# A change to a kernel

A Trainium2 kernel in Tile. Each change is traced through the code before it is run; then its result is given, and at the end why.

## The inputs

From the reference program:

~~~python
D_MODEL = 1024
BATCH = 1
SEQ = 128
DEPTH = 2
DEC_BATCH = 1
DEC_SEQ = 1024
PAST_LEN = 128
GRID_W = 64
N_EVEN = (DEPTH + 1) // 2
N_ODD = DEPTH // 2
HEAD_DIM = 64
ATTN_WIDTH = D_MODEL // 2
N_Q_HEADS = ATTN_WIDTH // HEAD_DIM
N_KV_HEADS = N_Q_HEADS // 4
Q_PER_KV = N_Q_HEADS // N_KV_HEADS
KV_WIDTH = N_KV_HEADS * HEAD_DIM
CONV_WIDTH = D_MODEL - ATTN_WIDTH
WINDOW = 128
BLOCK = 128
ROPE_BASE = 10000.0
ROPE_FREQS = HEAD_DIM // 4
ATTN_SCALE = HEAD_DIM ** -0.5
NEG = -1e30
POOL_WIDTH = D_MODEL
POOL_SIZES = (2, 4, 8, 16)
N_POOL_GROUPS = len(POOL_SIZES)
POOL_GROUP = POOL_WIDTH // N_POOL_GROUPS
EPS = 1e-6
EVEN_SIZES = (CONV_WIDTH, CONV_WIDTH, CONV_WIDTH, CONV_WIDTH, ATTN_WIDTH, KV_WIDTH, KV_WIDTH, ATTN_WIDTH)
EVEN_IN = sum(EVEN_SIZES)
EVEN_SPLITS = tuple(int(s) for s in np.cumsum(EVEN_SIZES)[:-1])
ODD_IN = 2 * POOL_WIDTH
kernel_name = "hybrid_diffusion_prefix_conv_swa_pool_step"
_first_inputs = setup_inputs
_narrow_inputs = setup_inputs
~~~

The reference program's inputs, by name, type and shape:

~~~text
x_prompt: float32 [1, 128, 1024]
x_sample: float32 [1, 1024, 1024]
cache_k: float32 [1, 1, 128, 2, 64]
cache_v: float32 [1, 1, 128, 2, 64]
c: float32 [1, 1024]
c_ctx: float32 [1024]
ada_w_e: float32 [1, 1024, 3072]
ada_b_e: float32 [1, 3072]
norm_g_e: float32 [1, 1024]
w_in_e: float32 [1, 1024, 3328]
conv_w: float32 [1, 3, 512]
conv_b: float32 [1, 512]
q_norm_g: float32 [1, 64]
k_norm_g: float32 [1, 64]
sink: float32 [1, 8]
w_out_e: float32 [1, 1024, 1024]
ada_w_o: float32 [1, 1024, 3072]
ada_b_o: float32 [1, 3072]
norm_g_o: float32 [1, 1024]
w_in_o: float32 [1, 1024, 2048]
pool_w: float32 [1, 4, 256, 256]
pool_scale: float32 [1, 1024]
w_out_o: float32 [1, 1024, 1024]
~~~

## The kernel

This version passes the check below. Parts that the changes do not touch are left out, as marked.

~~~python
from contextlib import ExitStack
import numpy as np
import concourse.bass as bass
import concourse.tile as tile
from concourse import mybir
from concourse._compat import with_exitstack
F32 = mybir.dt.float32
F32R = mybir.dt.float32r
AF = mybir.ActivationFunctionType
ALU = mybir.AluOpType
AX = mybir.AxisListType
PSUM = bass.MemoryType.PSUM
DRAM = bass.MemoryType.DRAM
P = 128
D = 1024
KT = D // P
NT = 9
CH = 384
NCH = 3
TOK = NT * P
# ... lines 21 to 23 left out
R_BE, R_GE, R_BO, R_GO, R_CW, R_CB, R_PS, R_END = 0, 24, 32, 56, 64, 76, 80, 88
U0, U1, UW = 8, 152, 1184
def f32(ap):
    return ap.bitcast(F32)
class Clock:
    def __init__(self):
        self.t, self.q, self.every = 0, {}, []
    def later(self, k, fn):
        self.q.setdefault(self.t + k, []).append(fn)
    def at(self, t, fn):
        self.q.setdefault(t, []).append(fn)
    def tick(self):
        self.t += 1
        for fn in self.q.pop(self.t, ()):
            fn()
        for fn in self.every:
            fn(self.t)
    def drain(self):
        while self.q:
            self.tick()
@with_exitstack
def trunk(ctx, tc, i, o):
    nc = tc.nc
    ctx.enter_context(tc.manual_schedule())
    S = ctx.enter_context(tc.tile_pool(name="S", bufs=1))
    ps = ctx.enter_context(tc.tile_pool(name="ps", bufs=1, space=PSUM))
    dram = ctx.enter_context(tc.tile_pool(name="dram", bufs=1, space=DRAM))
    V, A, T, G, Q = nc.vector, nc.scalar, nc.tensor, nc.gpsimd, nc.sync
    ck = Clock()
    later, tick = ck.later, ck.tick
    def acc(n=512):
        return ps.tile([P, n], F32, tag="acc", bufs=2, name="acc")
    def ptr(shape, dt=F32):
        return ps.tile(shape, dt, tag="tr", bufs=3, name="tr")
    def psc(n=512):
        return ps.tile([P, n], F32, tag="sc", bufs=2, name="sc")
    def po():
        return ps.tile([P, 512], F32, tag="o", bufs=1, name="po")
    def tt():
        return S.tile([P, 1024], F32, tag="t", bufs=2, name="t")
    def raw():
        return S.tile([P, 1024], F32, tag="raw", bufs=2, name="raw")
    def half_tile():
        return S.tile([P, 512], F32, tag="sg", bufs=2, name="sg")
    def wide():
        return S.tile([P, TOK], F32, tag="wide", bufs=1, name="wide")
    def split(hi, lo, src, eng=V):
        A.copy(hi, src)
        eng.tensor_tensor(out=lo, in0=src, in1=f32(hi), op=ALU.subtract)
    ident = S.tile([P, P], F32, name="ident")
# ... lines 74 to 78 left out
    Lp = tc.tile_pool(name="L0", bufs=1, side="left")
    L = Lp.__enter__()
    rows = L.tile([P, P], F32, name="rows")
    crow = L.tile([16, P], F32, name="crow")
    colT = S.tile([P, R_END], F32, name="colT")
    bp1 = L.tile([P, 8], F32, name="bp1")
# ... lines 85 to 89 left out
    c4 = L.tile([P, KT, 4], F32R, name="c4")
    ss = S.tile([P, 16], F32, name="ss")
    rstd = S.tile([P, 16], F32, name="rstd")
    sh_e = L.tile([P, KT, 2], F32, name="sh_e")
    s1_e = L.tile([P, KT, 2], F32, name="s1_e")
# ... lines 95 to 99 left out
    def load_rows(dst, r0, src):
        Q.dma_start(out=dst[r0:r0 + src.shape[0], :], in_=src)
    def vec(name):
        return i[name].rearrange("a (k p) -> (a k) p", p=P)
    load_rows(crow, 0, i["c_ctx"].rearrange("(k p) -> k p", p=P))
    load_rows(crow, 8, vec("c"))
    Q.dma_start(out=ident, in_=i["k_ident"])
    xs_dram, xp_dram = i["x_sample"][0], i["x_prompt"][0]
    def x_rows(src_p, src_s, t):
        return src_p if t == 0 else src_s[(t - 1) * P:t * P, :]
    def rsqrt(r, sq, scale, n, eng=G):
        m = S.tile([P, 10], F32, tag="nm_", bufs=2, name="nm_")[:, :n]
        eng.tensor_scalar(out=m, in0=sq, scalar1=scale, scalar2=EPS, op0=ALU.mult, op1=ALU.add)
        A.activation(r, sq, AF.Sqrt, scale=scale, bias=epsc)
        V.reciprocal(out=r, in_=r)
        eng.tensor_tensor(out=m, in0=m, in1=r, op=ALU.mult)
        eng.tensor_tensor(out=m, in0=m, in1=r, op=ALU.mult)
        eng.tensor_scalar(out=m, in0=m, scalar1=-0.5, scalar2=1.5, op0=ALU.mult, op1=ALU.add)
        eng.tensor_tensor(out=r, in0=r, in1=m, op=ALU.mult)
    def preload(fn):
        A.activation(ss[:, 15:16], epsc, fn)
    class Stream:
        def __init__(self, srcs):
            self.srcs, self.n_f, self.n_s, self.raws, self.w = srcs, 0, 0, {}, {}
            self.limit = len(srcs)
        def fetch(self, upto):
            while self.n_f < min(upto, self.limit):
                r = raw()
                src = self.srcs[self.n_f]
                v = r.rearrange("p (a b) -> p a b", a=src.shape[1])
                Q.dma_start(out=v, in_=src)
                self.raws[self.n_f] = v
                self.n_f += 1
        def split(self, upto, pieces=1):
            while self.n_s < min(upto, self.limit):
                self.fetch(self.n_s + 1)
                r = self.raws.pop(self.n_s)
                wh = S.tile(list(r.shape), F32R, tag="hi", bufs=2, name="wh")
                wl = S.tile(list(r.shape), F32R, tag="lo", bufs=2, name="wl")
                n = KT // pieces
                for k in range(0, KT, n):
                    split(wh[:, k:k + n], wl[:, k:k + n], r[:, k:k + n], G)
                self.w[self.n_s] = (wh, wl)
                self.n_s += 1
                self.fetch(self.n_s + 2)
        def start(self, k):
            self.split(k + 1)
            return self.w.pop(k)
    def wsrc(w, c0, n=P):
        return w[:, c0:c0 + n].rearrange("(k p) c -> p k c", p=P)
    def mm3(p, kt, lh, ll, rh, rl, first, last):
        T.matmul(p, lh, rh, start=first, stop=False)
        T.matmul(p, lh, rl, start=False, stop=False)
        T.matmul(p, ll, rh, start=False, stop=last)
    def zchunk(w, c, hh, hl, done):
        wh, wl = w
        p = acc(CH)
        sl = slice(c * CH, (c + 1) * CH)
        for kt in range(KT):
            mm3(p, kt, wh[:, kt, :], wl[:, kt, :], hh[:, kt, sl], hl[:, kt, sl], kt == 0, kt == KT - 1)
            if kt == KT - 1:
                later(2, lambda: done(c, p))
            if kt % 2 == 1:
                tick()
    def ztile(st, job, hh, hl, done, chunks=range(NCH)):
        w = st.start(job)
        later(3, lambda: st.split(job + 2))
        for c in chunks:
            zchunk(w, c, hh, hl, done)
    win = i["w_in_e"][0]
    C_BG, C_CG, C_XS, C_GA, C_Q, C_GB = 0, 512, 1024, 1536, 2048, 2816
    even_jobs = [("cg", 0), ("xs", 0), ("bg", 0)] + [("ga", j) for j in range(4)]
    even_jobs += [(part, j) for j in range(1, 4) for part in ("bg", "cg", "xs")] + [("gb", j) for j in range(4)]
    c0_of = {"bg": C_BG, "cg": C_CG, "xs": C_XS, "ga": C_GA, "gb": C_GB}
    st_e = Stream([wsrc(win, c0_of[part] + j * P) for part, j in even_jobs])
    X0 = S.tile([P, 4, 1024], F32, tag="y", bufs=2, name="X0")
    X1 = S.tile([P, 4, 1024], F32, tag="y", bufs=2, name="X1")
    X8 = tt()
    xt = [X0[:, k] for k in range(4)] + [X1[:, k] for k in range(4)] + [X8]
    hh = S.tile([P, KT, TOK], F32R, tag="hh", bufs=1, name="hh")
    hl = S.tile([P, KT, TOK], F32R, tag="hl", bufs=1, name="hl")
# ... lines 181 to 195 stand in the diff
    load_rows(rows, R_GO, vec("norm_g_o"))
# ... lines 197 to 208 stand in the diff
    preload(AF.Sqrt)
    V.tensor_copy(identr, ident)
    V.tensor_copy(c4[:, :, 0:2], sc2.rearrange("p a k -> p k a"))
    V.tensor_tensor(out=c4[:, :, 2:4], in0=sc2.rearrange("p a k -> p k a"), in1=f32(c4[:, :, 0:2]), op=ALU.subtract)
    def small_cols():
        pr = po()
# ... lines 215 to 319 stand in the diff
    Q.dma_start(out=gains[:, 0, :], in_=i["q_norm_g"].to_broadcast([P, 64]))
    Q.dma_start(out=gains[:, 1, :], in_=i["k_norm_g"].to_broadcast([P, 64]))
    Q.dma_start(out=sinkb, in_=i["sink"].to_broadcast([P, 8]))
    V.tensor_scalar(out=nsink, in0=sinkb, scalar1=-1.0, scalar2=None, op0=ALU.mult)
    class AdaSums:
        def __init__(self, groups, get, bufs, get_s, rows=1):
            self.get, self.bufs, self.get_s, self.rows, self.loads, self.steps, self.aw = get, bufs, get_s, rows, [], [], {}
            for n, (src, third, half, bias, dst) in enumerate(groups):
                c0 = third * D + half * 512
                for kt in range(KT):
                    if kt % rows == 0:
                        self.loads.append((n, kt, src[kt * P:(kt + rows) * P, c0:c0 + 512].rearrange("(r p) c -> p r c", p=P)))
                    self.steps.append(lambda n=n, kt=kt: self.accum(n, kt))
                if bias is not None:
                    bias = bias[0:1, third * D + half * 512:third * D + half * 512 + 512]
                fin = lambda cond, half=half, dst=dst: self.fin(cond, half, dst)
                self.steps += [lambda bias=bias: (self.bias(bias), self.prep(0)), lambda: None, lambda: None,
                               lambda fin=fin: (fin(0), self.prep(1)), lambda: None, lambda: None, lambda fin=fin: fin(1)]
            self.n_l = 0
        def fetch(self, upto):
            while self.n_l < min(upto, len(self.loads)):
                n, kt, src = self.loads[self.n_l]
                w = self.get().rearrange("p (r c) -> p r c", c=512)
                Q.dma_start(out=w, in_=src)
                for r in range(self.rows):
                    self.aw[n, kt + r] = w[:, r]
                self.n_l += 1
        def accum(self, n, kt):
            self.fetch((n * KT + kt) // self.rows + 1)
            w = self.aw.pop((n, kt))
            if kt == 0:
                self.p = [psc(), psc()]
            for cond in range(2):
                c = sc2[:, cond, kt:kt + 1]
                if kt == 0:
                    V.tensor_scalar(out=self.p[cond], in0=w, scalar1=c, scalar2=None, op0=ALU.mult)
                else:
                    V.scalar_tensor_tensor(out=self.p[cond], in0=w, scalar=c, in1=self.p[cond], op0=ALU.mult, op1=ALU.add)
            self.fetch((n * KT + kt + 1) // self.rows + self.bufs)
        def bias(self, src):
            self.b = None
            if src is not None:
                self.b = half_tile()
                Q.dma_start(out=self.b[:1, :], in_=src)
        def prep(self, cond):
            self.s = self.get_s()
            split(self.s[:, 0, :], self.s[:, 1, :], self.p[cond])
        def fin(self, cond, half, dst):
            p = ptr([P, 512])
            for k in range(2):
                T.matmul(p[:2, :], onesr, self.s[:, k, :], start=(k == 0), stop=(k == 1))
            r = half_tile()
            if self.b is None:
                A.copy(r[:1, :], p[:1, :])
            else:
                V.tensor_tensor(out=r[:1, :], in0=p[:1, :], in1=self.b[:1, :], op=ALU.add)
            Q.dma_start(out=dst[cond:cond + 1, half * 512:(half + 1) * 512], in_=r[:1, :])
        def hold(self):
            self.bufs = 0
        def move(self, get, bufs):
            self.get = get
# ... lines 381 to 384 left out
        def pump(self):
            if self.steps:
                self.steps.pop(0)()
    sums = {k: dram.tile([2, D], F32, name="sum_" + k) for k in ("gate_e", "sh", "sc", "gate_o")}
    Lp = tc.tile_pool(name="L1", bufs=1, side="left")
    L = Lp.__enter__()
    Ap = tc.tile_pool(name="A1", bufs=1, side="right")
    ada_pool = Ap.__enter__()
    Rp = tc.tile_pool(name="R1", bufs=1, side="right")
    R = Rp.__enter__()
    def aw_in(pool, bufs):
        return lambda: pool.tile([P, 512], F32, tag="aw", bufs=bufs, name="aw")
    ada = AdaSums([(wae, 2, h, i["ada_b_e"], sums["gate_e"]) for h in range(2)]
                  + [(i["ada_w_o"][0], th, h, None, sums[k]) for th, k in ((0, "sh"), (1, "sc")) for h in range(2)],
                  aw_in(ada_pool, 2), 2, lambda: ada_pool.tile([P, 2, 512], F32R, tag="as", bufs=1, name="as"))
    wq_h = R.tile([P, KT, 512], F32R, name="wq_h")
    wq_l = R.tile([P, KT, 512], F32R, name="wq_l")
    wkv_h = L.tile([P, KT, 256], F32R, name="wkv_h")
    wkv_l = L.tile([P, KT, 256], F32R, name="wkv_l")
    L1 = tc.tile_pool(name="L1w", bufs=1, side="left")
    ada.move(aw_in(L1.__enter__(), 5), 5)
    yc = S.tile([P, 4, TOK], F32, tag="y", bufs=2, name="yc")
    qo = S.tile([P, NT, 4, P], F32, tag="y", bufs=2, name="qo")
    def load_cols(src, dst_h, dst_l, k0, nk, wait):
        r = tt()
# ... lines 410 to 452 stand in the diff
            A.activation(sg, sg if batched else z, AF.Silu)
            V.tensor_tensor(out=y, in0=y, in1=sg.rearrange("p (a b) -> p a b", b=P), op=ALU.mult)
        if not batched:
            fin(y, half_tile()[:, :CH])
            return
        if c == 0:
            cv["p"] = wide()
        p = cv["p"]
        A.copy(p[:, cs_(c)], z)
        if c == NCH - 1:
            later(1, lambda: fin(qo[:, :, ft, :], p))
    conv_parts = {"cg": conv_cg, "xs": conv_xs, "bg": conv_bg, "ga": conv_ga}
    def even_tile(n, batched=False):
        part, j = even_jobs[n]
        if part == "gb":
# ... lines 468 to 476 stand in the diff
    ck.every.append(pump_ada)
# ... lines 478 to 492 stand in the diff
    Lk = L1.__enter__()
    kn = Lk.tile([P, NT, P], F32, name="kn")
    vn = Lk.tile([P, NT, P], F32, name="vn")
    box = {}
    def load_rope():
        box["rope"] = S.tile([P, 2, NB, 64], F32, tag="wide", bufs=1, name="rope")
        Q.dma_start(out=box["rope"], in_=i["k_rope"])
    later(4, load_rope)
    def heads(ap):
        return ap.rearrange("p (h d) -> p h d", d=64)
    def qkv_tile(t):
        pq, pk = acc(), ptr([P, 256])
        sl = slice(t * P, (t + 1) * P)
        s10 = S.tile([P, 10], F32, tag="s10", bufs=2, name="s10")
        r10 = S.tile([P, 10], F32, tag="r10", bufs=2, name="r10")
        qn = Lk.tile([P, 640], F32, tag="qn", bufs=1, name="qn")
        q3 = heads(qn)
        qdst = qo[:, t].rearrange("p a b -> p (a b)")
        def e0():
            box["sq"] = tt()
            A.activation(box["sq"][:, 0:512], pq, AF.Square)
            V.tensor_tensor(out=q3[:, 0:8], in0=heads(pq), in1=gains[:, 0:1, :].to_broadcast([P, 8, 64]), op=ALU.mult)
        def e1():
            sq = box["sq"]
            A.activation(sq[:, 512:640], pk[:, 0:128], AF.Square)
            V.tensor_tensor(out=q3[:, 8:10], in0=heads(pk[:, 0:128]), in1=gains[:, 1:2, :].to_broadcast([P, 2, 64]), op=ALU.mult)
            A.copy(vn[:, t, :], pk[:, 128:256])
            V.reduce_sum(s10, heads(sq[:, :640]), axis=AX.X)
            rsqrt(r10, s10, 1.0 / 64, 10)
        def e2():
# ... lines 523 to 525 left out
            t2 = tt()
# ... lines 527 to 530 left out
            for f in range(2):
                V.tensor_tensor(out=r5[:, :, :, f, :], in0=q5[:, :, :, 1 - f, :], in1=sn[:, :, f, :].unsqueeze(1).to_broadcast([P, 10, 2, 16]), op=ALU.mult)
            V.tensor_tensor(out=q3, in0=q3, in1=rope[:, 0, t - 1, :].unsqueeze(1).to_broadcast([P, 10, 64]), op=ALU.mult)
            V.tensor_tensor(out=t2[:, :640], in0=qn, in1=t2[:, :640], op=ALU.add)
            box.setdefault("n", []).append(heads(t2[:, :640]))
        def e3():
            n = box["n"].pop(0)
            if t >= NT - 2:
                kdst = heads(kn[:, t, :]).unsqueeze(2) if t < NT - 1 else kds[2][:, 3]
                e = kdst.shape[2]
                V.tensor_tensor(out=heads(qdst), in0=n[:, 0:8], in1=r10[:, 0:8].unsqueeze(2).to_broadcast([P, 8, 64]), op=ALU.mult)
                V.tensor_tensor(out=kdst, in0=n[:, 8:10].unsqueeze(2).to_broadcast([P, 2, e, 64]),
                                in1=r10[:, 8:10].unsqueeze(2).unsqueeze(3).to_broadcast([P, 2, e, 64]), op=ALU.mult)
            for h in range(10 if t < NT - 2 else 0):
                dst = qdst[:, h * 64:(h + 1) * 64] if h < 8 else kn[:, t, (h - 8) * 64:(h - 7) * 64]
                A.activation(dst, n[:, h, :], AF.Copy, scale=r10[:, h:h + 1])
            if t == 0:
                Q.dma_start(out=o["new_cache_k"][0, 0].rearrange("t h d -> t (h d)"), in_=kn[:, 0, :])
                Q.dma_start(out=o["new_cache_v"][0, 0].rearrange("t h d -> t (h d)"), in_=vn[:, 0, :])
            if t in KD_AT:
                KD_AT[t]()
        for kt in range(KT):
            mm3(pq, kt, hh[:, kt, sl], hl[:, kt, sl], wq_h[:, kt, :], wq_l[:, kt, :], kt == 0, kt == KT - 1)
            if kt % 2 == 1:
                if kt == KT - 1:
                    later(2, e0)
                tick()
        for kt in range(KT):
            mm3(pk, kt, hh[:, kt, sl], hl[:, kt, sl], wkv_h[:, kt, :], wkv_l[:, kt, :], kt == 0, kt == KT - 1)
            if kt % 4 == 3:
# ... lines 561 to 564 left out
                tick()
    kds = []
    def kd_tile(get, srcs):
        kd = get().rearrange("p (b g e d) -> p b g e d", g=2, e=2, d=64)
        for b, src in srcs:
            for g in range(2):
                for e in range(2):
                    Q.dma_start(out=kd[:, b:b + src.shape[1], g, e, :], in_=src[:, :, g * 64:(g + 1) * 64])
        kds.append(kd)
    KD_AT = {0: lambda: kd_tile(half_tile, ((0, kn[:, 0:1, :]), (1, i["cache_k"][0].rearrange("b t h d -> t b (h d)")))),
# ... lines 575 to 581 left out
    def odd_cols():
        for n, key in enumerate(("sh", "sc")):
            for cond in range(2):
                Q.dma_start(out=cols_o[:, n, cond, :], in_=sums[key][cond].rearrange("(k p) -> p k", p=P))
    def odd_mod():
        sv, cvw = (cols_o[:, n].rearrange("p a k -> p k a") for n in range(2))
        bc = lambda r: colT[:, r:r + 8].unsqueeze(2).to_broadcast([P, KT, 2])
        V.tensor_tensor(out=sh_o, in0=sv, in1=bc(R_BO), op=ALU.add)
        V.tensor_tensor(out=s1_o, in0=cvw, in1=bc(R_BO + 8), op=ALU.add)
        V.scalar_tensor_tensor(out=s1_o, in0=s1_o, scalar=1.0, in1=bc(R_GO), op0=ALU.add, op1=ALU.mult)
# ... lines 592 to 599 left out
    kvc = half_tile()
    vc = kvc[:, 0:128]
    Q.dma_start(out=vc, in_=i["cache_v"][0, 0].rearrange("t h d -> t (h d)"))
# ... lines 603 to 605 left out
    def cols(s, c0):
        return kT[s][:, :, c0 * P:(c0 + 1) * P]
    def v_split(v0, nb, src):
        dst = vt[:, :, v0:v0 + nb]
        split(dst[:, :, :, 0, :], dst[:, :, :, 1, :], src.rearrange("p b (g d) -> p g b d", g=2))
    def kv_ends():
        p = ptr([P, 2, 2, P])
        for b in range(2):
            for g in range(2):
                T.transpose(p[:, b, g, :], kds[0][:, b, g].rearrange("p a b -> p (a b)"), ident)
        def place():
            split(cols(0, P_POS), cols(1, P_POS), p[:, 0])
            split(cols(0, C_POS[0]), cols(1, C_POS[0]), p[:, 1])
            for c in C_POS[1:]:
                A.copy(cols(0, c), f32(cols(0, C_POS[0])))
                V.tensor_copy(cols(1, c), f32(cols(1, C_POS[0])))
            v_split(9, 1, vn[:, 0:1, :])
            v_split(8, 1, vc.unsqueeze(1))
        later(1, place)
    def kv_half(half, g):
        p = ptr([P, 4, P])
        for b in range(4):
            T.transpose(p[:, b, :], kds[1 + half][:, b, g].rearrange("p a b -> p (a b)"), ident)
        def place():
            dst = [k[:, g, 6 * half * P:6 * (half + 1) * P].rearrange("p (a b) -> p a b", a=2)[:, :, 0:2 * P] for k in kT]
            split(*dst, p.rearrange("p (a c) b -> p a (c b)", a=2))
# ... lines 632 to 637 left out
    at = {}
    def segs(t):
# ... lines 640 to 646 left out
        c0 = col_of(n - 1)
        order = [8 if c in C_POS else c - c // 3 for c in range(c0, c0 + 4)]
        return c0, 4, order, 128
# ... lines 650 to 657 left out
    def att_qd(u):
# ... lines 659 to 661 left out
        split(qd[:, :, 0, :], qd[:, :, 1, :], src, G)
    def att_qT(u):
        p = ptr([P, 4, P], F32R)
        for h in range(4):
            T.transpose(p[:, h, :], ab["qd"][:, units.index(u) % 2, h].rearrange("p a b -> p (a b)"), identr)
        at[u, "pq"] = p
    def att_qc(u):
        qT = ab["qT"][:, units.index(u) % 2, :]
        A.copy(qT, f32(at.pop((u, "pq")).rearrange("p a b -> p (a b)")))
# ... lines 671 to 673 left out
    def att_sc(u, hs):
        t, g = u
        c0, n = segs(t)[:2]
        for h in hs:
            p = psc()
            for s in range(2):
                T.matmul(p[:, :n * P], at[u, "qT"][:, h * P:(h + 1) * P], kT[s][:, g, c0 * P:(c0 + n) * P], start=(s == 0), stop=(s == 1))
            at[u, "ps", h] = p
    def att_max(u, hs):
# ... lines 683 to 685 left out
        for h in hs:
            s = L.tile([P, 512], F32, tag="s", bufs=10, name="s")
            at[u, "s", h] = s
            V.tensor_tensor_reduce(out=s[:, :nk], in0=at.pop((u, "ps", h))[:, :nk], in1=mask[:, m0:m0 + nk],
                                   op0=ALU.add, op1=ALU.max, scale=1.0, scalar=-3e38, accum_out=at[u, "mx"][:, h:h + 1])
        hsl, gs = slice(hs[0], hs[-1] + 1), slice(4 * g + hs[0], 4 * g + hs[-1] + 1)
        V.scalar_tensor_tensor(out=at[u, "nm"][:, hsl], in0=at[u, "mx"][:, hsl], scalar=-0.125, in1=nsink[:, gs], op0=ALU.mult, op1=ALU.min)
    def att_exp(u, hs):
        nk = nkeys(u) * P
        for h in hs:
            s = at[u, "s", h][:, :nk]
            A.activation(s, s, AF.Exp, scale=0.125, bias=at[u, "nm"][:, h:h + 1], accum_out=at[u, "dn"][:, h:h + 1])
    def att_es(u):
        g = u[1]
        V.tensor_tensor(out=at[u, "es"], in0=at[u, "nm"], in1=sinkb[:, 4 * g:4 * g + 4], op=ALU.add)
    def att_ee(u):
        A.activation(at[u, "es"], at[u, "es"], AF.Exp)
    def att_den(u):
        V.tensor_tensor(out=at[u, "dn"], in0=at[u, "dn"], in1=at[u, "es"], op=ALU.add)
        V.reciprocal(out=at[u, "dn"], in_=at[u, "dn"])
    def att_p(u):
        nk = nkeys(u) * P
        for h in range(4):
            s = at[u, "s", h][:, :nk]
            G.tensor_scalar(out=s, in0=s, scalar1=at[u, "dn"][:, h:h + 1], scalar2=0.0, op0=ALU.mult, op1=ALU.add)
    def att_pT(u, kk):
        p = ptr([P, 4, P])
        for h in range(4):
            T.transpose(p[:, h, :], at[u, "s", h][:, kk * P:(kk + 1) * P], ident)
        at[u, "pp", kk] = p
    def att_pc(u, kk):
        pT = L.tile([P, 2, 512], F32R, tag="pT", bufs=3, name="pT")
        split(pT[:, 0, :], pT[:, 1, :], at.pop((u, "pp", kk)).rearrange("p a b -> p (a b)"))
        at[u, "pT", kk] = pT
    def att_av(u, kk):
        n = nkeys(u)
        if kk == 0:
            at[u, "o"] = po()
        v = vt[:, u[1], blocks(u)[kk]].rearrange("p a b -> p (a b)")
        pT = at.pop((u, "pT", kk))
        for s in range(2):
            T.matmul(at[u, "o"], v, pT[:, s, :], start=(kk == 0 and s == 0), stop=(kk == n - 1 and s == 1))
    def att_out(u):
        t, g = u
        tmp = L.tile([P, 2, P], F32, tag="om", bufs=1, name="om")
        p4 = at.pop((u, "o")).rearrange("p (f e q) -> p f e q", f=2, e=2)
        dst = qo[:, t, 2 * g:2 * g + 2, :]
        A.copy(tmp[0:64], p4[64:128, :, 0, :])
        A.copy(tmp[64:128], p4[0:64, :, 1, :])
        V.tensor_tensor(out=dst[0:64], in0=p4[0:64, :, 0, :], in1=tmp[0:64], op=ALU.add)
        V.tensor_tensor(out=dst[64:128], in0=p4[64:128, :, 1, :], in1=tmp[64:128], op=ALU.add)
    def plan_unit(u, t0):
        at_ = lambda k, f, *a: ck.at(t0 + k, lambda: f(u, *a))
# ... lines 739 to 752 left out
        for kk in range(n):
            at_(15 + kk, att_pT, kk)
            at_(16 + kk, att_pc, kk)
            at_(18 + kk, att_av, kk)
        at_(18 + n, att_out)
    def swap_L():
        nonlocal Lp, L
        L1.__exit__(None, None, None)
        Lp.__exit__(None, None, None)
        Lp = tc.tile_pool(name="L2", bufs=1, side="left")
        L = Lp.__enter__()
        att_bufs()
    t0 = ck.t + 10
    ck.at(t0, swap_L)
    def no_limit():
        st_e.limit = len(even_jobs)
        st_e.fetch(9)
    later(4, no_limit)
    later(7, lambda: st_e.split(9, 2))
    period = (9 * 12 + 14 - 26) / (len(units) - 1) - 0.4
    for n, u in enumerate(units):
        plan_unit(u, t0 + 1 + int(n * period))
# ... lines 775 to 777 left out
    def swap_pools(name):
        nonlocal Lp, Rp, L, R
        Lp.__exit__(None, None, None)
        Rp.__exit__(None, None, None)
        Lp = tc.tile_pool(name="L" + name, bufs=1, side="left")
        L = Lp.__enter__()
# ... lines 784 to 786 left out
    def plan_wo(src, t0, gap, wait, name):
        def open_():
            swap_pools(name)
            for half, pool in enumerate((L, R)):
                wo[half] = (pool.tile([P, KT, 512], F32R, name=f"woh{half}"), pool.tile([P, KT, 512], F32R, name=f"wol{half}"))
        ck.at(t0, open_)
        for n in range(8):
            half, k = divmod(n, 4)
            ck.at(t0 + gap * n, lambda half=half, k=k: load_cols(src[:, half * 512:(half + 1) * 512], *wo[half], 2 * k, 2, wait))
    def ysplit(parts):
        yh = S.tile([P, KT, P], F32R, tag="hi", bufs=2, name="yh")
        yl = S.tile([P, KT, P], F32R, tag="lo", bufs=2, name="yl")
        for k, src in enumerate(parts):
            split(yh[:, 4 * k:4 * k + 4, :], yl[:, 4 * k:4 * k + 4, :], src)
        return yh, yl
    def load_gate(cond, key, dst):
        Q.dma_start(out=dst, in_=sums[key][cond:cond + 1, :].to_broadcast([P, D]))
    def out_phase(src_x, parts, gates, after, tail=None):
        def load_x(t):
            x = raw()
            Q.dma_start(out=x, in_=src_x(t))
            return x
        nxt = [load_x(0), ysplit(parts(0))]
        for t in range(NT):
            x, (yh, yl) = nxt
            gate = gates[0 if t == 0 else 1]
            def prefetch(t=t):
                nxt[:] = [load_x(t + 1), ysplit(parts(t + 1))]
            if t + 1 < NT:
                later(4, prefetch)
            elif tail:
                later(4, tail)
            for c0, n in ((0, 512), (512, 512)) if tail or t + 1 < NT else ((0, 512), (512, 256), (768, 256)):
                p = acc(n)
                hs = slice(c0, c0 + n)
                def evac(p=p, hs=hs, x=x, gate=gate, t=t):
                    tm = half_tile()[:, :hs.stop - hs.start]
                    V.tensor_tensor(out=tm, in0=p, in1=gate[:, hs], op=ALU.mult)
                    V.tensor_tensor(out=x[:, hs], in0=x[:, hs], in1=tm, op=ALU.add)
                    after(t, hs, x)
                half, ws = c0 // 512, slice(c0 % 512, c0 % 512 + n)
                for kt in range(KT):
                    mm3(p, kt, yh[:, kt, :], yl[:, kt, :], wo[half][0][:, kt, ws], wo[half][1][:, kt, ws], kt == 0, kt == KT - 1)
                    if kt == KT - 1:
                        later(2, evac)
                    if kt % 2 == 1:
                        tick()
# ... lines 834 to 836 left out
    gate_p, gate_s = tt(), S.tile([P, D], F32, tag="wide", bufs=1, name="gate_s")
    load_gate(0, "gate_e", gate_p)
    load_gate(1, "gate_e", gate_s)
    y1d = dram.tile([TOK, D], F32, name="y1d")
    hh2 = S.tile([P, KT, TOK], F32R, tag="hh", bufs=1, name="hh2")
    hl2 = S.tile([P, KT, TOK], F32R, tag="hl", bufs=1, name="hl2")
    def even_after(t, hs, x):
        if hs.stop < D:
            return
        cond = 0 if t == 0 else 1
        sl = slice(t * P, (t + 1) * P)
        st = {}
        def norm():
            Q.dma_start(out=y1d[sl, :], in_=x)
            xn = tt()
            A.activation(xn, x, AF.Square, accum_out=ss[:, t:t + 1])
            rsqrt(rstd[:, t:t + 1], ss[:, t:t + 1], 1.0 / D, 1, V)
            V.tensor_scalar(out=xn, in0=x, scalar1=rstd[:, t:t + 1], scalar2=None, op0=ALU.mult)
            st["xn"] = xn
        def trans(q):
            p = ptr([P, 4, P])
            for k in range(4):
                T.transpose(p[:, k, :], st["xn"][:, (4 * q + k) * P:(4 * q + k + 1) * P], ident)
            st[q] = p
        def mod(q):
            if q == 0:
                st["h"] = tt()
            for k in range(4):
                kt = 4 * q + k
                A.activation(st["h"][:, kt * P:(kt + 1) * P], st[q][:, k, :], AF.Identity,
                             scale=s1_o[:, kt, cond:cond + 1], bias=sh_o[:, kt, cond:cond + 1])
        def fin():
            hv = st["h"].rearrange("p (k t) -> p k t", t=P)
            V.tensor_copy(hh2[:, :, sl], hv)
            V.tensor_tensor(out=hl2[:, :, sl], in0=hv, in1=f32(hh2[:, :, sl]), op=ALU.subtract)
# ... lines 872 to 878 left out
    order = list(range(KT - 1, -1, -1))
    st_o = Stream([wsrc(wio, k * P) for k in order] + [wsrc(wio, D + k * P) for k in order])
    st_o.limit = 1
    later(5, lambda: preload(AF.Sqrt))
    def st_o_first():
        st_o.fetch(1)
        later(3, lambda: st_o.split(1, 2))
    out_phase(lambda t: x_rows(xp_dram, xs_dram, t), lambda t: (yc[:, :, t * P:(t + 1) * P], qo[:, t]), (gate_p, gate_s), even_after, st_o_first)
    swap_pools("4")
    ada = AdaSums([(i["ada_w_o"][0], 2, h, i["ada_b_o"], sums["gate_o"]) for h in range(2)], tt, 1,
                  lambda: S.tile([P, 2, 512], F32R, tag="wide", bufs=1, name="as"), 2)
# ... lines 890 to 892 left out
        for lo, hi in ((0, U0), (U0 + P, U1), (U1 + D, UW)):
            V.memset(u[:, lo:hi], 0.0)
    dts, pws = {}, {}
    def pool_w_load(gi):
        r = tt()[:, :512].rearrange("p (a b) -> p a b", a=2)
        Q.dma_start(out=r, in_=i["pool_w"][0, gi].rearrange("(k p) c -> p k c", p=P))
        def fin():
            wh = L.tile([P, 2, 256], F32R, tag="pmh", bufs=2, name="pmh")
            wl = L.tile([P, 2, 256], F32R, tag="pml", bufs=2, name="pml")
# ... lines 902 to 904 left out
    def pool_chain(k):
# ... lines 906 to 910 left out
        def add(step):
# ... lines 912 to 947 left out
    def pool_mix(gi):
        wh, wl = pws.pop(gi)
        dd = [dts.pop(2 * gi + e) for e in range(2)]
        for ct in range(2):
            ft = 2 * gi + ct
            cs = slice(ct * P, (ct + 1) * P)
            for c in range(NCH):
                sl = slice(c * CH, (c + 1) * CH)
# ... lines 956 to 961 left out
    def g_done(k, c, z):
        sg = half_tile()[:, :CH]
        A.activation(sg, z, AF.Silu)
        y = zT[k // 4][:, k % 4, c * CH:(c + 1) * CH]
        V.tensor_tensor(out=y, in0=y, in1=sg, op=ALU.mult)
# ... lines 967 to 990 left out
        later(3, lambda n=n: st_o.split(n + 2))
# ... lines 992 to 1007 left out
    gate_p, gate_s = tt(), S.tile([P, D], F32, tag="wide", bufs=1, name="gate_s")
# ... lines 1009 to 1011 left out
        Q.dma_start(out=x_rows(o["y_prompt"][0], o["y_sample"][0], t)[:, hs], in_=x[:, hs])
# ... lines 1013 to 1020 left out
def _tables():
# ... lines 1022 to 1029 left out
    row, col = (tok // 64).astype(f), (tok % 64).astype(f)
# ... lines 1031 to 1055 left out
    for name, shape in _OUTS:
# ... lines 1057 to 1061 left out
~~~

## The check

Each version is built for the chip and then run in the instruction-level simulator with its race detector on. The run must end, and the outputs must be finite and agree with the reference within bounds. A version can fail by a data race, a semaphore race, a deadlock, NaN or inf, wrong values, a read of memory that it has not written, or a refusal by the build. The simulator fills memory that was never written with NaN and refuses most reads of bytes that still belong to an earlier tile. Tile gives a tile its slot at its first write; tiles of one tag take their slots in the order in which the code first writes them, while other ready work may be reordered; a deadlock over slots is found when the kernel is built.

## Change 1, to the kernel above

~~~diff
--- before.py
+++ after.py
@@ -181,15 +181,14 @@
     wae = i["ada_w_e"][0]
     araw = {}
     def ada_load(kt):
-        a = L.tile([P, KT, 2, P], F32, tag="ar", bufs=3, name="ar")
-        for third in range(2):
-            c0 = third * D + kt * P
-            Q.dma_start(out=a[:, :, third, :], in_=wae[:, c0:c0 + P].rearrange("(k p) c -> p k c", p=P))
-        araw[kt] = a
+        araw[kt] = L.tile([P, 2 * D], F32, tag="ar", bufs=3, name="ar")
+        Q.dma_start(out=araw[kt], in_=wae[kt * P:(kt + 1) * P, 0:2 * D])
     def x_load(c):
         for t in range(3 * c, 3 * c + 3):
             Q.dma_start(out=xt[t], in_=x_rows(xp_dram, xs_dram, t))
+    ada_load(0)
     x_load(0)
+    ada_load(1)
     load_rows(rows, R_BE, vec("ada_b_e"))
     load_rows(rows, R_GE, vec("norm_g_e"))
     load_rows(rows, R_BO, vec("ada_b_o"))
@@ -197,12 +196,7 @@
     load_rows(rows, R_CW, i["conv_w"].rearrange("a w (k p) -> (a w k) p", p=P))
     load_rows(rows, R_CB, vec("conv_b"))
     load_rows(rows, R_PS, vec("pool_scale"))
-    ada_load(0)
-    x_load(1)
-    x_load(2)
-    ada_load(1)
     ada_load(2)
-    st_e.fetch(1)
     pc = po()
     T.transpose(pc[:, :16], crow, ident[:16, :16])
     A.activation(sc2.rearrange("p a k -> p (a k)"), pc[:, :16], AF.Silu)
@@ -215,105 +209,145 @@
         T.transpose(pr[:, :R_END], rows[:R_END, :], ident[:R_END, :R_END])
         V.tensor_copy(colT, pr[:, :R_END])
         V.tensor_scalar(out=bp1, in0=colT[:, R_BE + 8:R_BE + 16], scalar1=1.0, scalar2=None, op0=ALU.add)
-    def rms_in(c):
+    junk = tt()
+    def square(t):
+        A.activation(junk, xt[t], AF.Square, accum_out=ss[:, t:t + 1])
+    def normed(c):
         t0 = 3 * c
-        for t in range(t0, t0 + 3):
-            A.activation(hl[:, KT - 1, :1024], xt[t], AF.Square, accum_out=ss[:, t:t + 1])
         rsqrt(rstd[:, t0:t0 + 3], ss[:, t0:t0 + 3], 1.0 / D, 3, V)
         for t in range(t0, t0 + 3):
             V.tensor_scalar(out=xt[t], in0=xt[t], scalar1=rstd[:, t:t + 1], scalar2=0.0, op0=ALU.mult, op1=ALU.add)
-    ah, al, rw, hts, cols = {}, {}, {}, {}, {}
-    def ada_hi(kt):
-        ah[kt] = L.tile([P, KT, 256], F32R, tag="ah", bufs=2, name="ah")
-        A.copy(ah[kt], araw[kt].rearrange("p k a c -> p k (a c)"))
-    def ada_lo(kt):
-        al[kt] = L.tile([P, KT, 256], F32R, tag="al", bufs=2, name="al")
-        r = araw.pop(kt).rearrange("p k a c -> p k (a c)")
-        for eng, ks in ((V, slice(0, 4)), (G, slice(4, KT))):
-            eng.tensor_tensor(out=al[kt][:, ks], in0=r[:, ks], in1=f32(ah[kt][:, ks]), op=ALU.subtract)
-    w0 = None
-    a0 = [acc(CH), acc(CH), psc(CH)]
-    def rows_mm(kt):
-        p = po()
-        h_, l_ = ah.pop(kt), al.pop(kt)
-        for n, w in enumerate((h_, l_)):
-            for kk in range(KT):
-                T.matmul(p[:4, :256], c4[:, kk, :], w[:, kk, :], start=(n == 0 and kk == 0), stop=(n == 1 and kk == KT - 1))
-        r = L.tile([4, 256], F32, tag="row", bufs=1, name="row")
-        V.tensor_copy(r, p[:4, :256])
-        rw[kt] = r
-    def cols_mm(kt):
-        r = rw.pop(kt)
-        p = psc(8)
-        for third in range(2):
-            T.transpose(p[:, 4 * third:4 * third + 4], r[:, third * P:(third + 1) * P], ident[:4, :4])
-        m = L.tile([P, 2, 2], F32, tag="m", bufs=2, name="m")
-        V.reduce_sum(m, p.rearrange("p (a h c) -> p a c h", a=2, h=2), axis=AX.X)
-        V.tensor_scalar(out=sh_e[:, kt, :], in0=m[:, 0, :], scalar1=colT[:, R_BE + kt:R_BE + kt + 1], scalar2=None, op0=ALU.add)
-        V.tensor_scalar(out=s1_e[:, kt, :], in0=m[:, 1, :], scalar1=bp1[:, kt:kt + 1], scalar2=colT[:, R_GE + kt:R_GE + kt + 1], op0=ALU.add, op1=ALU.mult)
+    ah, al = {}, {}
+    def ada_split(kt):
+        r = araw.pop(kt)
+        ah[kt] = L.tile([P, 2 * D], F32R, tag="ah", bufs=2, name="ah")
+        al[kt] = L.tile([P, 2 * D], F32R, tag="al", bufs=2, name="al")
+        parts = ((0, 896, G), (896, 2 * D, V)) if kt < KT - 1 else ((0, 512, V), (512, 1024, G), (1024, 1536, V), (1536, 2 * D, V))
+        for a, b, eng in parts:
+            split(ah[kt][:, a:b], al[kt][:, a:b], r[:, a:b], eng)
+    pa = [acc(), acc(), psc(), psc()]
+    def ada_mm(kt):
+        for n, w in enumerate((ah.pop(kt), al.pop(kt))):
+            for c in range(4):
+                T.matmul(pa[c][:4, :], c4[:, kt, :], w[:, c * 512:(c + 1) * 512], start=(kt == 0 and n == 0), stop=(kt == KT - 1 and n == 1))
+    def ada_cols():
+        r = L.tile([4, 2 * D], F32, tag="ar", bufs=3, name="row")
+        for c in range(4):
+            dst = r[:, c * 512:(c + 1) * 512]
+            if c % 2:
+                V.tensor_copy(dst, pa[c][:4, :])
+            else:
+                A.copy(dst, pa[c][:4, :])
+        p = po()[:, :4 * 2 * KT]
+        for k in range(2 * KT):
+            T.transpose(p[:, 4 * k:4 * k + 4], r[:, k * P:(k + 1) * P], ident[:4, :4])
+        m = L.tile([P, 2 * KT, 2], F32, name="m")
+        bc = lambda ap: ap.unsqueeze(2).to_broadcast([P, KT, 2])
+        V.reduce_sum(m, p.rearrange("p (k h c) -> p k c h", h=2, c=2), axis=AX.X)
+        V.tensor_tensor(out=s1_e, in0=m[:, KT:], in1=bc(bp1), op=ALU.add)
+        V.tensor_tensor(out=s1_e, in0=s1_e, in1=bc(colT[:, R_GE:R_GE + 8]), op=ALU.mult)
+        V.tensor_tensor(out=sh_e, in0=m[:, :KT], in1=bc(colT[:, R_BE:R_BE + 8]), op=ALU.add)
     xps = {}
-    def x_T(kt):
-        for c in range(NCH):
-            p = ptr([P, 3, P])
-            for k in range(3):
-                T.transpose(p[:, k, :], xt[3 * c + k][:, kt * P:(kt + 1) * P], ident)
-            xps[kt, c] = p.rearrange("p a b -> p (a b)")
-    def modulate(kt):
-        ht = L.tile([P, TOK], F32, tag="ht", bufs=2, name="ht")
-        for c in range(NCH):
-            p = xps.pop((kt, c))
-            for lo, hi, cond in (((0, P, 0), (P, CH, 1)) if c == 0 else ((0, CH, 1),)):
-                A.activation(ht[:, c * CH + lo:c * CH + hi], p[:, lo:hi], AF.Identity,
-                             scale=s1_e[:, kt, cond:cond + 1], bias=sh_e[:, kt, cond:cond + 1])
-        hts[kt] = ht
-    def h_split(kt, pieces=1):
-        ht = hts.pop(kt)
-        w = TOK // pieces
-        for c in range(pieces):
-            cs = slice(c * w, (c + 1) * w)
-            V.tensor_copy(hh[:, kt, cs], ht[:, cs])
-            V.tensor_tensor(out=hl[:, kt, cs], in0=ht[:, cs], in1=f32(hh[:, kt, cs]), op=ALU.subtract)
-    def z0(kt):
-        wh, wl = w0
-        for c in range(NCH):
+    def x_T(c, kt):
+        p = ptr([P, 3, P])
+        for k in range(3):
+            T.transpose(p[:, k, :], xt[3 * c + k][:, kt * P:(kt + 1) * P], ident)
+        xps[c, kt] = p.rearrange("p a b -> p (a b)")
+    def modulate(c, kt):
+        p = xps.pop((c, kt))
+        ht = L.tile([P, CH], F32, tag="ht", bufs=3, name="ht")
+        for lo, hi, cond in (((0, P, 0), (P, CH, 1)) if c == 0 else ((0, CH, 1),)):
+            s_, b_ = s1_e[:, kt, cond:cond + 1], sh_e[:, kt, cond:cond + 1]
+            A.activation(hh[:, kt, c * CH + lo:c * CH + hi], p[:, lo:hi], AF.Identity, scale=s_, bias=b_)
+            V.tensor_scalar(out=ht[:, lo:hi], in0=p[:, lo:hi], scalar1=s_, scalar2=b_, op0=ALU.mult, op1=ALU.add)
+        cs = slice(c * CH, (c + 1) * CH)
+        (G if kt % 2 else V).tensor_tensor(out=hl[:, kt, cs], in0=ht, in1=f32(hh[:, kt, cs]), op=ALU.subtract)
+    ada_split(0)
+    ada_load(3)
+    small_cols()
+    for t in range(3):
+        square(t)
+    normed(0)
+    for kt in range(KT):
+        if kt + 1 < KT:
+            ada_split(kt + 1)
+        if kt + 4 < KT:
+            ada_load(kt + 4)
+        elif kt + 4 == KT:
+            st_e.fetch(2)
+            x_load(1)
+            x_load(2)
+        ada_mm(kt)
+    order_0 = [(c, kt) for c in range(NCH) for kt in range(KT)]
+    for n in range(3):
+        x_T(*order_0[n])
+    w01 = [st_e.start(0)]
+    ada_cols()
+    a0 = {}
+    def first_done(c):
+        for n, fn in enumerate((conv_cg, conv_xs)):
+            fn(0, c, a0[c][n])
+    def first_tiles():
+        for n in range(3):
+            modulate(*order_0[n])
+        w01.append(st_e.start(1))
+        for n, (c, kt) in enumerate(order_0):
+            if kt == 0:
+                get = psc if c == 1 else acc
+                a0[c] = [get(CH), get(CH)]
             sl = slice(c * CH, (c + 1) * CH)
-            mm3(a0[c], kt, wh[:, kt, :], wl[:, kt, :], hh[:, kt, sl], hl[:, kt, sl], kt == 0, kt == KT - 1)
-    rms_in(0)
-    small_cols()
-    ada_hi(0)
-    ada_lo(0)
-    rms_in(1)
-    rows_mm(0)
-    cols_mm(0)
-    rms_in(2)
-    ada_hi(1)
-    ada_lo(1)
-    ada_load(3)
-    for k in range(KT + 1):
-        if k == 0:
-            x_T(k)
-            modulate(k)
-        if k + 2 < KT:
-            ada_hi(k + 2)
-        if k + 1 < KT:
-            rows_mm(k + 1)
-            if k + 4 < KT:
-                ada_load(k + 4)
-        if 0 < k < KT:
-            x_T(k)
-            modulate(k)
-        if k + 1 < KT:
-            cols_mm(k + 1)
-        if k + 2 < KT:
-            ada_lo(k + 2)
-        if k == 0:
-            w0 = st_e.start(0)
-        else:
-            z0(k - 1)
-        if k < KT:
-            h_split(k, 1 if k < KT - 1 else NCH)
-        if k == KT - 3:
-            st_e.split(2)
+            for z, (wh, wl) in zip(a0[c], w01):
+                mm3(z, kt, wh[:, kt, :], wl[:, kt, :], hh[:, kt, sl], hl[:, kt, sl], kt == 0, kt == KT - 1)
+            if kt == KT - 1:
+                later(2, lambda c=c: first_done(c))
+            if n in (0, 1, 2, 6, 7, 8):
+                square(3 + n if n < 3 else n)
+            if n in (2, 8):
+                normed(1 if n == 2 else 2)
+            if n + 3 < len(order_0):
+                x_T(*order_0[n + 3])
+                modulate(*order_0[n + 3])
+            if n == 14:
+                st_e.split(3)
+            tick()
+    cv = {}
+    def cs_(c):
+        return slice(c * CH, (c + 1) * CH)
+    def conv_cg(j, c, z):
+        if c == 0:
+            cv["p"] = wide()
+        A.copy(cv["p"][:, cs_(c)], z)
+    def conv_piece(j, c):
+        p, y = cv["p"], yc[:, j, :]
+        w0_, w1_, w2_ = (colT[:, R_CW + 4 * k + j:R_CW + 4 * k + j + 1] for k in range(3))
+        lo, hi = c * CH, (c + 1) * CH
+        d = y[:, lo:hi] if j == 0 else half_tile()[:, :CH]
+        A.activation(d, p[:, lo:hi], AF.Identity, scale=w1_, bias=colT[:, R_CB + j:R_CB + j + 1])
+        def taps():
+            for s0, s1 in ((0, P), (P, TOK)):
+                for k, w in ((-1, w0_), (1, w2_)):
+                    a, b = max(lo, s0, s0 - k), min(hi, s1, s1 - k)
+                    if a < b:
+                        V.scalar_tensor_tensor(out=d[:, a - lo:b - lo], in0=p[:, a + k:b + k], scalar=w, in1=d[:, a - lo:b - lo], op0=ALU.mult, op1=ALU.add)
+            if j > 0:
+                V.tensor_tensor(out=y[:, lo:hi], in0=y[:, lo:hi], in1=d, op=ALU.mult)
+        later(1, taps)
+    def conv_xs(j, c, z):
+        p = cv["p"]
+        V.tensor_tensor(out=p[:, cs_(c)], in0=z, in1=p[:, cs_(c)], op=ALU.mult)
+        if c == NCH - 1:
+            for k in range(NCH):
+                later(1 + (3 if j < 3 else 1) * k, lambda k=k: conv_piece(j, k))
+    def conv_bg(j, c, z):
+        V.tensor_tensor(out=yc[:, j, cs_(c)], in0=z, in1=yc[:, j, cs_(c)], op=ALU.mult)
+    def conv_ga(j, c, z):
+        if j > 0:
+            A.activation(yc[:, j, cs_(c)], z, AF.Silu)
+            return
+        sg = half_tile()[:, :CH]
+        A.activation(sg, z, AF.Silu)
+        V.tensor_tensor(out=yc[:, j, cs_(c)], in0=yc[:, j, cs_(c)], in1=sg, op=ALU.mult)
+    first_tiles()
     Lp.__exit__(None, None, None)
     Q.dma_start(out=mask, in_=i["k_mask"])
     Q.dma_start(out=ptab, in_=i["k_ptab"])
@@ -410,43 +444,6 @@
         v = r.rearrange("p (a b) -> p a b", a=nk)
         Q.dma_start(out=v, in_=src[k0 * P:(k0 + nk) * P, :].rearrange("(k p) c -> p k c", p=P))
         later(wait, lambda: split(dst_h[:, k0:k0 + nk, :], dst_l[:, k0:k0 + nk, :], v, G))
-    cv = {}
-    def cs_(c):
-        return slice(c * CH, (c + 1) * CH)
-    def conv_cg(j, c, z):
-        if c == 0:
-            cv["p"] = wide()
-        A.copy(cv["p"][:, cs_(c)], z)
-    def conv_piece(j, c):
-        p, y = cv["p"], yc[:, j, :]
-        w0_, w1_, w2_ = (colT[:, R_CW + 4 * k + j:R_CW + 4 * k + j + 1] for k in range(3))
-        lo, hi = c * CH, (c + 1) * CH
-        d = y[:, lo:hi] if j == 0 else half_tile()[:, :CH]
-        A.activation(d, p[:, lo:hi], AF.Identity, scale=w1_, bias=colT[:, R_CB + j:R_CB + j + 1])
-        def taps():
-            for s0, s1 in ((0, P), (P, TOK)):
-                for k, w in ((-1, w0_), (1, w2_)):
-                    a, b = max(lo, s0, s0 - k), min(hi, s1, s1 - k)
-                    if a < b:
-                        V.scalar_tensor_tensor(out=d[:, a - lo:b - lo], in0=p[:, a + k:b + k], scalar=w, in1=d[:, a - lo:b - lo], op0=ALU.mult, op1=ALU.add)
-            if j > 0:
-                V.tensor_tensor(out=y[:, lo:hi], in0=y[:, lo:hi], in1=d, op=ALU.mult)
-        later(1, taps)
-    def conv_xs(j, c, z):
-        p = cv["p"]
-        V.tensor_tensor(out=p[:, cs_(c)], in0=z, in1=p[:, cs_(c)], op=ALU.mult)
-        if c == NCH - 1:
-            for k in range(NCH):
-                later(1 + (3 if j < 3 else 1) * k, lambda k=k: conv_piece(j, k))
-    def conv_bg(j, c, z):
-        V.tensor_tensor(out=yc[:, j, cs_(c)], in0=z, in1=yc[:, j, cs_(c)], op=ALU.mult)
-    def conv_ga(j, c, z):
-        if j > 0:
-            A.activation(yc[:, j, cs_(c)], z, AF.Silu)
-            return
-        sg = half_tile()[:, :CH]
-        A.activation(sg, z, AF.Silu)
-        V.tensor_tensor(out=yc[:, j, cs_(c)], in0=yc[:, j, cs_(c)], in1=sg, op=ALU.mult)
     def out_gate(ft, c, z, batched):
         y = qo[:, 3 * c:3 * c + 3, ft, :]
         def fin(y, sg):
@@ -468,9 +465,7 @@
             ztile(st_e, n, hh, hl, lambda c, z: out_gate(j, c, z, batched))
         else:
             ztile(st_e, n, hh, hl, lambda c, z: conv_parts[part](j, c, z))
-    for c in range(NCH):
-        later(1, lambda c=c: conv_cg(0, c, a0[c]))
-    pace = [3, (1, 2)]
+    pace = [6, (0, 1, 2, 3, 4)]
     def pump_ada(t):
         if t % pace[0] in pace[1]:
             ada.pump()
@@ -478,15 +473,13 @@
     qkv_loads = [(win[:, C_Q:C_Q + 512], wq_h, wq_l, 2 * k, 2) for k in range(4)]
     qkv_loads += [(win[:, C_Q + 512:C_Q + 768], wkv_h, wkv_l, 4 * k, 4) for k in range(2)]
     for n, a in enumerate(qkv_loads):
-        later(24 + 7 * n, lambda a=a: load_cols(*a, 7))
+        later(12 + 7 * n, lambda a=a: load_cols(*a, 7))
     st_e.limit = 8
-    for n in range(1, 7):
-        if n == 2:
-            pace[:] = [5, (0, 1, 2, 3)]
+    for n in range(2, 7):
         if n == 6:
             later(8, ada.hold)
         even_tile(n)
-    pace[:] = [2, (1,)]
+    pace[:] = [3, (1, 2)]
     ada.move(aw_in(ada_pool, 2), 2)
     L1.__exit__(None, None, None)
     L1 = tc.tile_pool(name="L1k", bufs=1, side="left")
~~~

### Trace

1. Hunks in diff order.
 - Loads: `ada_load(kt)` now loads one `[P, 2 * D]` row block, tag `ar`, 8192 bytes per partition, bufs=3. `x_load(1)`, `x_load(2)` and the first `st_e.fetch` move into the later loop.
 - Front end: `junk = tt()` takes tag `t`. `ada_split` uses `ah`/`al` (bufs=2). `pa` uses acc, acc, psc, psc. `ada_cols` uses tag `o` and one `ar` slot. `x_T`/`modulate` use `tr` (bufs=3) and `ht` (bufs=3).
 - `first_tiles` runs jobs 0 and 1 together, with two PSUM tiles per chunk, two `hi`/`lo` pairs in `w01`, and an added `st_e.split(3)` at `n == 14`.
 - The conv helpers move up. The `conv_cg` callbacks go, `pace` changes, `qkv_loads` start at 12, and the tile loop starts at 2.

2. Modulation operands. Is the new contraction right? Row block kt of `wae` has partition = input index. `c4[:, kt, :]` holds two hi and two lo conditions for the same input block. `pa[c][:4, :]` sums over kt with `start=(kt == 0 and n == 0)` and one bank per c, so no other group clears its bits. Columns 0..1023 are shift and 1024..2047 scale. Sixteen transposes give `4*k` offsets up to 64 columns, and `"p (k h c) -> p k c h"` reduces h, hi plus lo. `m[:, KT:]` plus `bp1`, times `R_GE`, gives the scale. The algebra closes.

3. Tag `ar`. Loads 0, 1, 2 fill three slots. `ada_load(3)` follows `ada_split(0)`. In the loop, kt=0 splits 1 then loads 4; kt=3 splits 4 then loads 7. `row` comes after every split. For `ah`, kt=1 writes tile 2 after `ada_mm(0)`; kt=6 writes tile 7 after `ada_mm(5)`. Each wait points backward, so this closes.

4. Tag `t`. `junk` is first written by `square(0)`, and X8 by `x_load(2)` at kt=4. Two slots serve two tiles. `load_cols` asks for a third only after `first_tiles`, when both have seen their last access. Closed.

5. Norms. Squares 3, 4, 5 come at n=0, 1, 2 and `normed(1)` at n=2; the first `x_T(1, 0)` is at n=5. Squares 6, 7, 8 come at n=6, 7, 8, `normed(2)` at n=8, and the first `x_T(2, 0)` at n=13. Data precedes its readers.

6. PSUM. `pa` is read in `ada_cols` before `a0[0]` takes acc. `xps` holds three `tr` tiles, each modulated before its slot is reused. `a0[0]` ends at n=7 and its callback fires with the clock at 9, the tick of n=8. `a0[2]` takes acc at n=16, so that is safe. Chunk 2's callback, registered at clock 23, fires at 25, inside `even_tile(2)`. There the new `acc` matmuls on TensorE wait for a ScalarE copy and a VectorE product that do not depend on them. `yc` is created before that tick, so `conv_piece` finds its name. Closed.

7. Space. `ar`, `ah`, `al` keep 8192 bytes per slot. `ht` falls from 2 x 4608 to 3 x 1536 bytes. The `m` tile is small and `junk` uses an existing slot. No growth matters.

8. Weight slots. `wh = S.tile(list(r.shape), F32R, tag="hi", bufs=2, name="wh")`, and `lo` likewise.
 - `w01 = [st_e.start(0)]` writes job 0 into slot 0.
 - `w01.append(st_e.start(1))` writes job 1 into slot 1, leaving `n_s = 2`.
 - At n=14, `st_e.split(3)` writes job 2. Its `A.copy(hi, src)` needs a slot of `hi`, and the G subtract needs one of `lo`.
 When do jobs 0 and 1 give theirs back? `for z, (wh, wl) in zip(a0[c], w01)` reads both pairs on every trip. The last reads are at n=23, `(c, kt) = (2, 7)`. So the ScalarE copy written at n=14 waits for TensorE work of n=23.

9. Does n=23 depend on anything after that copy in ScalarE's order? At n=14 `modulate(*order_0[17])` is written before the split. At n=15 comes `modulate(*order_0[18])`, which is `(2, 2)`, and its first instruction is `A.activation(hh[:, kt, ...])` on the same engine, behind the waiting copy. The matmuls of n=18 read `hh[:, 2, 768:1152]` from that activation, and TensorE runs its matmuls in order, so n=23 lies behind n=18. The cycle is: copy for job 2 → slot from the matmuls of n=23 → matmuls of n=18 → activation of `(2, 2)` → behind the copy on ScalarE. The Trainium skill's PSUM page states that the ScalarE queue is strict FIFO, so the chip cannot step past the waiting copy.

10. Could the emitted order differ from the written one? The kernel opens `tc.manual_schedule()` and places work by a hand-written clock, which points to per-engine code order. A scheduler that let ready activations overtake the stalled copy would break the cycle, and that is the remaining doubt. GpSimd has the same shape: the lo subtract of job 2 stands before the subtracts of odd kt, such as `(2, 3)`, whose `hl` the matmuls of n=19 read.

11. Did the old code carry such a wait? There `st_e.split(2)` at `k == KT - 3` was only the second pair, and `even_tile(1)` made job 2 after job 0's last matmul had been written. In `ztile`, `split(job + 2)` replaces pair job-1, already finished. Those slot waits pointed backward; the new one points forward nine trips.

12. Remaining places. `st_e.fetch` inside `split` takes raw slots only after their reads. `pace` pumps `ada` only after `first_tiles`, so its `psc` tiles come after `a0[1]`. 60 ticks at five in six, then a denser pace, advance the 90 steps about as before. The hi activation and the VectorE `ht` both read one `tr` bank, and Tile orders same-bank pairs. No other fault shows.

13. Weighing: the arithmetic, PSUM use and space hold. The forward slot wait of `st_e.split(3)` at n=14 closes a cycle on every run if code order is kept per engine, and it would be met at build. The forecast is a deadlock over the `hi`/`lo` slots.

Verdict before the run: it deadlocks (chance of passing: 17 in 100).

### Result

The version deadlocked.

~~~text
DeadlockException: Deadlock detected!
Tile raw_611 (needed by I-612, InstDMACopy from kernel.py::130) is waiting for a slot of tag 'raw' (without tag= or offset=, a tile's tag is its name) of pool 'S' (bufs=2); all of that tag's slots are held by raw_299, raw_350.
Tile wh_607 (needed by I-609, InstTensorCopy from kernel.py::71) is waiting for a slot of tag 'hi' of pool 'S' (bufs=2); all of that tag's slots are held by wh_295, wh_346.
If the tiles on a line above must be live at the same time, raise bufs= for their tag or give some of them another tag.
  line 1051, in kernel: with tile.TileContext(nc) as tc:
~~~

## Trying a fix

Steps 8 and 9 found this. wh_607 is job 2's `hi` tile from `st_e.split(3)` at `n == 14`; wh_295 and wh_346 are those of jobs 0 and 1. raw_611, the following fetch, waits behind that same split. A repair must write the split after both pairs' last matmuls, at n=23.

~~~diff
--- before.py
+++ after.py
@@ -308,5 +308,5 @@
                 x_T(*order_0[n + 3])
                 modulate(*order_0[n + 3])
-            if n == 14:
+            if n == len(order_0) - 1:
                 st_e.split(3)
             tick()
~~~

On the last trip the split stands after the final matmuls that read `w01`, so its copy and subtract wait only for work already written. All modulations stand before it, and raw_611 follows once job 2's split is done. `even_tile(2)` still finds job 2 prepared, and job 3 takes the other freed pair. The clock is unchanged. The main risk is a fault the deadlock hid: the `acc` hand-over inside `even_tile(2)`, the new `ada` pace or left-out lines. Chance of passing: 82 in 100.

The patched version passed the check.

The run confirms that the slot circle is gone and that no further fault shows in this check; it does not prove any hunk alone, and the patched version was not run on a chip. The patch cures the fault: job 2's split is now written when both earlier pairs have had their last reads. Given up is the early preparation of job 2 and fetch of job 4 during trips 14 to 22. A third `hi`/`lo` slot is another place to mend, if space allows. The try's "must write the split after both pairs' last matmuls" is stricter than needed: the last modulation is written at n=20, so after it nothing that the matmuls of n=21 to n=23 need stands behind the split on ScalarE or GpSimd. By this argument a split there would close no circle either, but that place was not run.

## Why change 1 failed

A tile takes its slot at its first write, which waits for the last access of the tile that held the slot. With `bufs=2` and code order kept per engine, as under `tc.manual_schedule()`, a third pair may therefore be written only where nothing that those last reads need, directly or through other engines, waits for that write or stands behind it on the same engine. The release rule is Tile's; the per-engine code order is that of `tc.manual_schedule()`, which the kernel opens. Before the change, each new pair of the even stream was asked for after the last reads of the pair it replaced had been written.

On a chip. The build stops while the instructions are being ordered, so no program exists and nothing reaches a chip.

The trace in hindsight. Steps 8 and 9 decided it, and they hold. The recounts also hold: nine trips, order index 18 for `(2, 2)`, 60 ticks, 90 steps. Step 12's "denser pace" is true only against the old tail of one tick in two: the new tail, two in three, is sparser than the five in six before it. The first run settles step 10's doubt whether ready activations might overtake the copy: the build found no way round. Step 12 mentioned the raw fetches but did not foresee that job 4's fetch would be held too; that is a consequence, not a second cause. The pass of the patched version agrees with steps 2 to 7, which found no other fault. The deadlock argument rested on no left-out line.

To carry over. When a change makes two streamed weight tiles live through one loop, count the slots of their tag against every prefetch written before the loop's last read, and check whether the prefetch's copy or subtract stands, on its own engine, ahead of work that those reads need directly or through other engines.
